# A change to a kernel

A Trainium2 kernel in raw Bass. Each change is traced through the code before it is run; then its result is given, and at the end why.

## The inputs

From the reference program:

~~~python
D_MODEL = 1024
BATCH = 1
SEQ = 512
DEPTH = 2
EPS = 1e-6
MLSTM_HEADS = 4
MLSTM_HEAD_DIM = 128
MLSTM_WIDTH = MLSTM_HEADS * MLSTM_HEAD_DIM
MLSTM_CHUNK = 128
CONV_GROUPS = 4
CONV_CH = D_MODEL // 2
CONV_K = 3
IN0_WIDTH = 4 * MLSTM_WIDTH + 2 * MLSTM_HEADS + 3 * CONV_CH
MIX0_WIDTH = MLSTM_WIDTH + CONV_CH
SB_HEADS = 16
SB_HEAD_DIM = D_MODEL // SB_HEADS
SB_BLOCK = 128
PEER_HEADS = 8
PEER_NKEYS = 128
PEER_EXPERTS = PEER_NKEYS * PEER_NKEYS
PEER_QDIM = 256
PEER_HALF = PEER_QDIM // 2
PEER_TOPK = 16
PEER_TOKEN_BLOCK = 128
kernel_name = "hybrid_mlstm_conv_stickbreak_peer"
_drawn_inputs = setup_inputs
def setup_inputs(seed: int = 0) -> dict:
    key = jax.random.key(seed)
    ks = iter(jax.random.split(key, 40))
    nrm = lambda shape, s: jax.random.normal(next(ks), shape, jnp.float32) * s
    gain = lambda n: 1.0 + 0.02 * jax.random.normal(next(ks), (n,), jnp.float32)
    D = D_MODEL
    inp = {}
    inp["x"] = nrm((BATCH, SEQ, D), 1.0)
    inp["c"] = nrm((BATCH, D), 1.0)
    inp["l0_ada_w"] = nrm((D, 6 * D), 0.2 * D ** -0.5)
    inp["l0_ada_b"] = nrm((6 * D,), 0.01)
    inp["l0_norm_mix"] = gain(D)
    inp["l0_w_in"] = nrm((D, IN0_WIDTH), D ** -0.5)
    inp["l0_b_igate"] = nrm((MLSTM_HEADS,), 0.5)
    inp["l0_b_fgate"] = jnp.linspace(3.0, 6.0, MLSTM_HEADS, dtype=jnp.float32) + nrm((MLSTM_HEADS,), 0.1)
    inp["l0_conv_w"] = nrm((CONV_K, CONV_CH), CONV_K ** -0.5)
    inp["l0_mlstm_norm"] = gain(MLSTM_WIDTH)
    inp["l0_w_out"] = nrm((MIX0_WIDTH, D), MIX0_WIDTH ** -0.5)
    inp["l0_norm_ffn"] = gain(D)
    inp["l0_peer_wq"] = nrm((D, PEER_HEADS * PEER_QDIM), D ** -0.5)
    inp["l0_peer_k1"] = nrm((PEER_NKEYS, PEER_HALF), PEER_HALF ** -0.5)
    inp["l0_peer_k2"] = nrm((PEER_NKEYS, PEER_HALF), PEER_HALF ** -0.5)
    inp["l0_peer_u"] = nrm((PEER_EXPERTS, D), D ** -0.5)
    inp["l0_peer_v"] = nrm((PEER_EXPERTS, D), PEER_HEADS ** -0.5)
    inp["l1_ada_w"] = nrm((D, 6 * D), 0.2 * D ** -0.5)
    inp["l1_ada_b"] = nrm((6 * D,), 0.01)
    inp["l1_norm_mix"] = gain(D)
    inp["l1_w_qkv"] = nrm((D, 3 * D), D ** -0.5)
    inp["l1_q_norm"] = gain(SB_HEAD_DIM)
    inp["l1_k_norm"] = gain(SB_HEAD_DIM)
    inp["l1_w_out"] = nrm((D, D), D ** -0.5)
    inp["l1_norm_ffn"] = gain(D)
    inp["l1_peer_wq"] = nrm((D, PEER_HEADS * PEER_QDIM), D ** -0.5)
    inp["l1_peer_k1"] = nrm((PEER_NKEYS, PEER_HALF), PEER_HALF ** -0.5)
    inp["l1_peer_k2"] = nrm((PEER_NKEYS, PEER_HALF), PEER_HALF ** -0.5)
    inp["l1_peer_u"] = nrm((PEER_EXPERTS, D), D ** -0.5)
    inp["l1_peer_v"] = nrm((PEER_EXPERTS, D), PEER_HEADS ** -0.5)
    return inp
def setup_inputs(seed=0):
    import zlib
    import numpy as np
    out = dict(_drawn_inputs(seed))
    spreads = {}
    factors = {'l0_b_igate': 43.312,
     'l0_mlstm_norm': 2.868,
     'l1_ada_b': 2.75,
     'l1_norm_mix': 3.281,
     'l1_q_norm': 6.577,
     'l1_k_norm': 6.454,
     'l1_norm_ffn': 10.156}
    for name, (base, spread) in spreads.items():
        noise = np.random.default_rng([zlib.crc32(name.encode()), seed]).standard_normal(out[name].shape)
        drawn = base * np.exp(spread * noise) if base else spread * noise
        out[name] = __import__('jax').numpy.asarray(drawn.astype(out[name].dtype))
    for name, factor in factors.items():
        out[name] = (out[name] * factor).astype(out[name].dtype)
    return out
~~~

## The kernel

This version passes the check below. Parts that the changes do not touch are left out, as marked.

~~~python
from contextlib import ExitStack
import concourse.bass as bass
from concourse import mybir
F32 = mybir.dt.float32
F32R = mybir.dt.float32r
BF16 = mybir.dt.bfloat16
U32 = mybir.dt.uint32
ALU = mybir.AluOpType
ACT = mybir.ActivationFunctionType
AX_X = mybir.AxisListType.X
ds = bass.ds
P = 128
SEQ = 512
D = 1024
DC = D // P
EPS = 1e-6
CH = SEQ // P
HEADS = 4
SB_HEADS = 16
HD = D // SB_HEADS
PH = 8
TOPK = 16
NKEYS = 128
GROUP = 8
NGROUP = NKEYS // GROUP
V_TURNS = (NGROUP - 4) // 2
UNIT = 2
U_EARLY, U_GATES = 40, 64
QUAD = 4
LOW_AHEAD = 2
BATCH = 64
NBATCH = SEQ // BATCH
LOWEST = -3.0e38
MASKED = -1.0e30
HEADS_FROM = 13
ADA_FROM = 11
NO_SIGN = 0x7FFFFFFF
N_IN = 29
N_OUT = DC
N_WQ = 2 * PH
N_DENSE = 2 * NKEYS
N_QKV = 3 * DC
IN0 = 0
OUT0 = IN0 + N_IN
# ... lines 45 to 50 left out
N_TILES = DENSE1 + N_DENSE
WQ = (WQ0, WQ1)
DENSE = (DENSE0, DENSE1)
OUTP = (OUT0, OUT1)
RING = 4
LEAD = 3
ADA = 6 * DC
def evacuators():
    dense = "a" * NKEYS + "d" * NKEYS
    layer = "d" * N_OUT + "a" * N_WQ + dense
    return "a" * N_IN + layer + "a" * N_QKV + layer
COUNTS = {"scores": N_WQ, "sc": N_WQ, "ranked": N_WQ, "gate_arg": 1, "gate_exp": 1, "ex": 3, "ex_tp": 3,
# ... lines 63 to 65 left out
NORMS = ("n0", "f0", "n1", "f1")
NORM_COUNTS = {"sq": DC, "acc": DC, "sum": 1, "var": 1, "std": 1, "diag": 2, "rstd": 1, "y": DC, "hi": DC, "lo": DC}
SHIFT = {"n0": (0, 0), "f0": (0, 3 * DC), "n1": (1, 0), "f1": (1, 3 * DC)}
def counted(layer):
    return {name: n * layer for name, n in COUNTS.items()}
def normed(tag, name):
    return NORMS.index(tag) * NORM_COUNTS[name]
EVAC = evacuators()
assert len(EVAC) == N_TILES
def emptied(kind, t):
    return EVAC[:t + 1].count(kind)
def build(nc, stream, x_t, c, ada, ada_b, gains, gate_b, conv_w, mnorm, keys, qk_norm, out_t):
# ... lines 78 to 81 left out
    def sb(name, shape, dt=F32):
        size = mybir.dt.size(dt)
        for n in shape[1:]:
            size *= n
        t = nc.alloc_sbuf_tensor_at(name, shape, dt, offset=place[0])
        place[0] += -(-size // 64) * 64
        assert place[0] <= limit, (name, place[0], limit)
        return t
# ... lines 90 to 101 left out
    mod = sb("mod", [P, 2, ADA])
    adab = sb("adab", [P, 2, ADA])
    gain = sb("gain", [P, 4, DC])
    scol = sb("scol", [P, 4, DC])
    g1p = sb("g1p", [P, 4, DC])
    gateb = sb("gateb", [HEADS, 2])
    convw = sb("convw", [P, HEADS, 3])
    mnormc = sb("mnormc", [P, HEADS])
    qkn = sb("qkn", [P, 2])
    keysT = sb("keysT", [P, 2, 2, NKEYS])
    cvec = sb("cvec", [P, D])
# ... lines 113 to 117 left out
    w_hi = sb("w_hi", [P, RING, D], F32R)
    w_lo = sb("w_lo", [P, RING, D], F32R)
    xT = sb("xT", [P, DC, SEQ])
    h_hi = sb("h_hi", [P, DC, SEQ], F32R)
    h_lo = sb("h_lo", [P, DC, SEQ], F32R)
    arena = place[0]
    KB = 1024
    ada_first = sb("ada_first", [P, 2 * DC, D])
    place[0] = arena + 64 * KB
    sq = sb("sq", [P, 2, SEQ])
    acc = sb("acc", [P, SEQ])
    hw = sb("hw", [P, DC, SEQ])
    place[0] = arena + 64 * KB
    diag = sb("diag", [P, 2, CH, P], F32R)
    assert place[0] <= limit
    place[0] = arena
    qT = sb("qT", [P, HEADS, SEQ])
    kT = sb("kT", [P, HEADS, SEQ])
    vT = sb("vT", [P, HEADS, SEQ])
    oT = sb("oT", [P, HEADS, SEQ])
# ... lines 138 to 140 left out
    chT = sb("chT", [P, HEADS, SEQ])
# ... lines 142 to 211 left out
    g_dram = [nc.dram_tensor(f"g_dram{l}", (NBATCH, P, NKEYS, BATCH), F32, kind="Internal").ap()
              for l in range(2)]
    gel_dram = [nc.dram_tensor(f"gel_dram{l}", (NKEYS, P, SEQ), F32, kind="Internal").ap() for l in range(2)]
    bank = [ctx.enter_context(nc.psum_tensor(f"bank{i}", [P, SEQ], F32)) for i in range(RING)]
    misc = [ctx.enter_context(nc.psum_tensor(f"misc{i}", [P, SEQ], F32)) for i in range(4)]
    sems = {}
    def S(name):
        if name not in sems:
            sems[name] = ctx.enter_context(nc.semaphore(name))
        return sems[name]
    landed = [S(f"landed{i}") for i in range(RING)]
    split_hi, split_lo, tile_done = S("split_hi"), S("split_lo"), S("tile_done")
    emptied_sem = {"a": S("emptied_a"), "d": S("emptied_d")}
    def wait(eng, sem, value):
        if isinstance(value, int) and value <= 0:
            return
        eng.wait_ge(sem, value)
    def zq(h, j, n):
        b = (bank, misc)[h % 2][min(j, 2)]
        return b[:, 0:P] if j == 3 else b[:, n * P:]
    def obank(h):
        return (bank, misc)[h % 2][3]
# ... lines 234 to 237 left out
        def load(i, s):
            sp_.dma_start(raw[:, s, :], stream[ds(i * RING + s, 1), :, :].rearrange("a p n -> p (a n)")
                          ).then_inc(landed[s], 16)
# ... lines 241 to 253 left out
        def link(ins, n=[0]):
            n[0] += 1
            ins.then_inc(S("pool_link"), 1)
            pool.wait_ge(S("pool_link"), n[0])
# ... lines 258 to 277 left out
        def low(t, off=0):
            s = t % RING
            pool.wait_ge(split_hi, t + 1 + off)
            pool.tensor_tensor(w_lo[:, s, :], raw[:, s, :], w_hi[:, s, :].bitcast(F32),
                               ALU.subtract).then_inc(split_lo, 1)
        def lows(first, end):
            wait(pool, split_lo, first)
            rounds = (end - first) // RING
            with pool.Fori(0, rounds) as i:
                for t in range(first, first + RING):
                    low(t, i * RING)
            for t in range(first + rounds * RING, end):
                low(t)
# ... lines 291 to 294 left out
    def _(act):
        def high(t, off=0):
            if t >= N_TILES:
                return
            s = t % RING
            act.wait_ge(landed[s], 16 * (t // RING + 1) + off * (16 // RING))
            wait(act, tile_done, t - RING + 1 + off)
            act.activation(w_hi[:, s, :], raw[:, s, :], ACT.Copy).then_inc(split_hi, 1)
        def link(ins, n=[0]):
            n[0] += 1
            ins.then_inc(S("act_link"), 1)
            act.wait_ge(S("act_link"), n[0])
        def square(tag, k, x_ready):
            act.wait_ge(*x_ready)
            wait(act, S("norm_acc"), normed(tag, "acc") + k - 1)
            act.activation(sq[:, k % 2, :], xT[:, k, :], ACT.Square).then_inc(S("norm_sq"), 1)
        small_in = [(xT[:], x_t), (cvec[:], c.partition_broadcast(P)), (adab[:], ada_b), (gain[:], gains),
                    (gateb[:], gate_b), (convw[:], conv_w), (mnormc[:], mnorm), (keysT[:], keys),
                    (qkn[:], qk_norm)]
        act.dma_start(small_in[0][0], small_in[0][1]).then_inc(S("x_landed"), 16)
        act.dma_start(small_in[1][0], small_in[1][1]).then_inc(S("c_landed"), 16)
        for n in range(4):
            act.dma_start(ada_first[:, 4 * n:4 * n + 4, :],
                          ada[4 * n:4 * n + 4, :, :].rearrange("a p n -> p a n")
                          ).then_inc(S(f"ada_first{n}"), 16)
        for dst, src in small_in[2:]:
            act.dma_start(dst, src).then_inc(S("small_landed"), 16)
        def ada_load(n, off=0):
            wait(act, S("ada_used"), n - 1 + off)
            src = ada[ds(2 * DC + n + off, 1), :, :].rearrange("a p n -> p (a n)")
            act.dma_start(ada_w[:, n % 2, :], src).then_inc(S(f"ada{n % 2}"), 16)
        act.wait_ge(S("const_ready"), 1)
        act.activation(ones_r[:], ones[:], ACT.Copy).then_inc(S("ones_r"), 1)
        act.wait_ge(S("c_landed"), 16)
        act.activation(cvec[:], cvec[:], ACT.Silu).then_inc(S("silu"), 1)
        for k in range(DC):
            square("n0", k, (S("x_landed"), 16))
        for t in range(LEAD):
            high(t)
        ada_load(0)
        ada_load(1)
        def norm(tag):
            l, part = SHIFT[tag]
            act.wait_ge(S("norm_var"), normed(tag, "var") + 1)
            act.activation(root_mean[:], root_mean[:], ACT.Sqrt).then_inc(S("norm_std"), 1)
            for k in range(DC):
                act.wait_ge(S("norm_y"), normed(tag, "y") + k + 1)
                act.activation(h_hi[:, k, :], hw[:, k, :], ACT.Identity, bias=mod[:, l, part + k:part + k + 1]
                               ).then_inc(S("norm_hi"), 1)
        norm("n0")
        def row_log():
            act.wait_ge(S("row_abs"), 1)
            act.preload_act_table_set("natural_log_exp_and_others")
            link(act.activation(t1[:], t1[:], ACT.Exp, scale=-1.0))
            act.activation(t1[:], t1[:], ACT.Ln, bias=1.0).then_inc(S("row_ln"), 1)
        def row_exps():
            act.wait_ge(S("row_m"), 1)
            for k in range(CH):
                mp = small[:, 0, k:k + 1]
                act.activation(iwrow[:, k, :], mrow[:, k, :], ACT.Exp, scale=-1.0, bias=mp)
                act.activation(small[:, 3, k:k + 1], small[:, 1, k:k + 1], ACT.Exp, scale=-1.0, bias=mp)
            act.activation(emrow[:], emrow[:], ACT.Exp, scale=-1.0).then_inc(S("row_exp"), 1)
            act.wait_ge(S("r_tp"), 1)
            for k in range(CH):
                last = act.activation(wrow[:, k, :], rrow[:, k, :], ACT.Exp, bias=small[:, 2, k:k + 1])
            last.then_inc(S("row_w"), 1)
        def head_work(h, step):
            if step == 0:
                act.wait_ge(S("v_tp"), h + 1)
                act.activation(v_nat[:, :, 0:P], misc[3][:].rearrange("p (c n) -> p c n", c=CH),
                               ACT.Copy).then_inc(S("v_nat"), 1)
                act.wait_ge(S("d_arg"), h + 1)
                act.activation(pt[:], pt[:], ACT.Exp, scale=-1.0).then_inc(S("d_exp"), 1)
            elif step == 2:
                act.wait_ge(S("den"), h + 1)
                act.activation(den_w[:, h, :], misc[1][:], ACT.Abs).then_inc(S("den_abs"), 1)
                act.wait_ge(S("hm"), h + 1)
                act.activation(qw[:, h, :], qT[:, h, :], ACT.Square).then_inc(S("hm_sq"), 1)
            elif step == 3:
                act.wait_ge(S("hm_var"), h + 1)
                act.activation(den_w[:, h, :], den_w[:, h, :], ACT.Sqrt).then_inc(S("hm_std"), 1)
        for m in range(N_IN):
            t = IN0 + m
            high(t + LEAD)
            if ADA_FROM <= m < ADA_FROM + 15:
                ada_load(2 * (m - ADA_FROM) + 2)
                ada_load(2 * (m - ADA_FROM) + 3)
            act.wait_ge(tile_done, t + 1)
            b = bank[t % RING]
            e = emptied_sem["a"]
# ... lines 385 to 389 left out
            elif which == 0:
                act.activation(qT[:, k, :], b[:], ACT.Copy, scale=float(P) ** -0.5).then_inc(e, 1)
            elif which == 6:
                act.activation(oT[:, k, :], b[:], ACT.Sigmoid).then_inc(e, 1)
            else:
                act.activation((kT, vT, cbT, ccT, chT)[which - 1][:, k, :], b[:], ACT.Copy).then_inc(e, 1)
            if m == 1:
                row_log()
            if m == 8:
                row_exps()
            if m >= HEADS_FROM:
                head_work(*divmod(m - HEADS_FROM, 4))
        for k in range(HEADS):
            act.wait_ge(S("conv"), k + 1)
            act.activation(h_hi[:, HEADS + k, :], chT[:, k, :], ACT.Copy).then_inc(S("conv_hi"), 1)
        for h in range(HEADS):
            act.wait_ge(S("mix"), h + 1)
            act.activation(h_hi[:, h, :], qT[:, h, :], ACT.Copy).then_inc(S("mix_hi"), 1)
        def projected_out(layer):
            for m in range(N_OUT):
                t = OUTP[layer] + m
                high(t + LEAD)
                square(f"f{layer}", m, (emptied_sem["d"], emptied("d", t)))
        def peer(layer):
            past = counted(layer)
            norm(f"f{layer}")
            def scores_out(m):
                act.wait_ge(S("scores"), past["scores"] + m + 1)
                act.activation(sc[:, m, :, :], misc[m % 2][:].rearrange("p (c n) -> p c n", c=CH),
                               ACT.Copy).then_inc(S("sc"), 1)
            for m in range(N_WQ):
                t = WQ[layer] + m
                high(t + LEAD)
                act.wait_ge(tile_done, t + 1)
                wait(act, S("scores"), past["scores"] + m - 1)
                act.activation(qs[:, m % 2, :], bank[t % RING][:], ACT.Copy
                               ).then_inc(emptied_sem["a"], 1)
                if m:
                    scores_out(m - 1)
# ... lines 429 to 431 left out
            def u_tile(n, off=0):
                t, s = t0 + n, n % 4
                high(t + LEAD, off)
                act.wait_ge(tile_done, t + 1 + off)
                wait(act, stored[s], past["gel_stored"] + 16 * (n // 4) + off * 4)
                act.activation(gel[:, s, :], bank[t % RING][:], ACT.Gelu).then_inc(emptied_sem["a"], 1)
                act.wait_ge(emptied_sem["a"], emptied("a", t) + off)
                act.dma_start(gel_dram[layer][ds(n + off, 1)].rearrange("a p t -> p (a t)"), gel[:, s, :]
                              ).then_inc(stored[s], 16)
# ... lines 441 to 519 left out
        def root(m):
            act.wait_ge(S("qk_var"), m + 1)
            act.activation(qrs[:], qrs[:], ACT.Sqrt).then_inc(S("qk_std"), 1)
        def v_out(k):
            act.wait_ge(S("av_tp"), k + 1)
            act.activation(av[:, :, k * P:(k + 1) * P], misc[k % 2][:].rearrange("p (c n) -> p c n", c=CH),
                           ACT.Copy).then_inc(S("av_out"), 1)
# ... lines 527 to 556 left out
        def stick_highs(h):
            wait(act, S("logw"), CH * h)
            for j in range(CH):
                act.wait_ge(S("sp"), CH * h + j + 1)
                act.activation(sp_hi[:, j, j * P:], sp[:, h % 2, j, j * P:], ACT.Copy
                               ).then_inc(S("sp_hi"), 1)
        def weights(h):
            for j in range(CH):
                act.wait_ge(S("logw"), CH * h + together[j])
                wait(act, S("att_out"), h)
                act.activation(att[:, j, j * P:], zq(h, j, j), ACT.Exp).then_inc(S("att"), 1)
        def mixed(h):
            o = HD * (h % 2)
            act.wait_ge(S("att_out"), h + 1)
            act.activation(h_hi[o:o + HD, h // 2, :], obank(h)[o:o + HD, :], ACT.Copy
                           ).then_inc(S("o_hi"), 1)
# ... lines 573 to 585 left out
        for m in range(DC):
            act.wait_ge(emptied_sem["d"], emptied("d", N_TILES - 1) - DC + m + 1)
            act.dma_start(out_t[:, m, :], xT[:, m, :]).then_inc(S("out_stored"), 16)
    @block.tensor
    def _(pe):
        def tile(t, hi, lo, off=0, ready=None):
            b = bank[t % RING]
            pe.wait_ge(split_lo, t + 1 + off)
            if t >= RING:
                k = EVAC[t - RING]
                pe.wait_ge(emptied_sem[k], emptied(k, t - RING) + off)
            for k in range(DC):
                if ready:
# ... lines 599 to 603 left out
                mm = pe.matmul(b[:], wl, hi(k), start=False, stop=(k == DC - 1))
            mm.then_inc(tile_done, 1)
        def h_tile(t, **kw):
            tile(t, lambda k: h_hi[:, k, :], lambda k: h_lo[:, k, :], **kw)
        def norm(tag):
            pe.wait_ge(S("norm_acc"), normed(tag, "acc") + DC)
            for k in range(CH):
                last = pe.matmul(misc[0][:, k:k + 1], acc[:, k * P:(k + 1) * P], mean[:], start=True, stop=True)
            last.then_inc(S("norm_sum"), 1)
            for n in range(2):
                pe.wait_ge(S("norm_diag"), normed(tag, "diag") + n + 1)
                last = pe.matmul(misc[1][:], ones_r[:], diag[:, n].rearrange("p c t -> p (c t)"), start=(n == 0),
                                 stop=(n == 1))
            last.then_inc(S("norm_rstd"), 1)
        def first_tiles(tag, t0):
            for t in (t0, t0 + 1):
                pe.wait_ge(split_lo, t + 1)
                if t >= RING:
                    pe.wait_ge(emptied_sem[EVAC[t - RING]], emptied(EVAC[t - RING], t - RING))
                for k in range(DC):
                    if t == t0:
                        pe.wait_ge(S("norm_hi"), normed(tag, "hi") + k + 1)
                    w = slice(k * P, (k + 1) * P)
                    pe.matmul(bank[t % RING][:], w_hi[:, t % RING, w], h_hi[:, k, :], start=(k == 0), stop=False)
                    pe.matmul(bank[t % RING][:], w_lo[:, t % RING, w], h_hi[:, k, :], start=False, stop=False)
            for t in (t0, t0 + 1):
                for k in range(DC):
                    if t == t0:
                        pe.wait_ge(S("norm_lo"), normed(tag, "lo") + k + 1)
                    mm = pe.matmul(bank[t % RING][:], w_hi[:, t % RING, k * P:(k + 1) * P], h_lo[:, k, :],
                                   start=False, stop=(k == DC - 1))
                mm.then_inc(tile_done, 1)
        pe.wait_ge(S("const_ready"), 1)
        pe.wait_ge(S("ones_r"), 1)
        norm("n0")
        def head_work(h, step):
            if step == 0:
                wait(pe, S("hm_var"), h)
                for k in range(CH - 1):
                    last = pe.transpose(misc[2][:, k * P:(k + 1) * P], kT[:, h, k * P:(k + 1) * P], ident[:])
                last.then_inc(S("k_tp"), 1)
                for k in range(CH):
                    last = pe.transpose(misc[3][:, k * P:(k + 1) * P], vT[:, h, k * P:(k + 1) * P], ident[:])
                last.then_inc(S("v_tp"), 1)
                pe.matmul(misc[0][:], rowsel[:, h, :], mrow[:], start=True, stop=True).then_inc(S("m_mm"), 1)
                for k in range(CH):
                    c_ = slice(k * P, (k + 1) * P)
                    last = pe.matmul(misc[1][:, c_], kT[:, h, c_], qT[:, h, c_], start=True, stop=True)
                last.then_inc(S("qk_mm"), 1)
            elif step == 1:
                pe.wait_ge(S("kw"), h + 1)
                pe.matmul(misc[2][:], rowsel[:, h, :], iwrow[:], start=True, stop=True
                          ).then_inc(S("iw_mm"), 1)
                pe.wait_ge(S("v_nat"), h + 1)
                pe.wait_ge(S("d_arg"), h + 1)
                for k in range(CH - 1):
                    b = (misc[3], misc[3], misc[0])[k]
                    o = (0, 2 * P, 0)[k]
                    last = pe.matmul(b[:, o:o + 2 * P], k_nat[:, k, :], v_nat[:, k, :], start=True, stop=True)
                last.then_inc(S("state_mm"), 1)
            elif step == 2:
                pe.wait_ge(S("pt"), h + 1)
                pe.wait_ge(S("qw"), h + 1)
                pe.wait_ge(S("state"), h + 1)
                for b, vn, st, done in ((misc[1], lambda k: ones[:], P, "den"),
                                        (misc[2], lambda k: v_nat[:, k, 0:P], 0, "num")):
                    for k in range(CH):
                        c_ = slice(k * P, (k + 1) * P)
                        last = pe.matmul(b[:, c_], vn(k), pt[:, c_], start=True, stop=(k == 0))
                        if k:
                            last = pe.matmul(b[:, c_], state[:, k - 1, st:st + P], qw[:, h, c_],
                                             start=False, stop=True)
                    last.then_inc(S(done), 1)
                pe.matmul(misc[0][:], rowsel[:, h, :], emrow[:], start=True, stop=True
                          ).then_inc(S("em_mm"), 1)
            else:
                pe.wait_ge(S("hm_sq"), h + 1)
                pe.matmul(misc[3][:], ones[:], qw[:, h, :], start=True, stop=True).then_inc(S("hm_ss"), 1)
        for m in range(N_IN):
            if m == 0:
                first_tiles("n0", IN0)
            elif m >= 2:
                h_tile(IN0 + m)
            if m == 5:
                pe.wait_ge(S("row_r"), 1)
                for k in range(CH):
                    last = pe.transpose(misc[0][:, k * HEADS:(k + 1) * HEADS], rrow[:, k, :],
                                        ident[0:HEADS, 0:HEADS])
# ... lines 692 to 702 left out
                last.then_inc(S("w_tp"), 1)
            if m == HEADS_FROM:
                pe.wait_ge(S("cols"), 3)
                pe.wait_ge(emptied_sem["a"], emptied("a", IN0 + 12))
            if m >= HEADS_FROM:
                head_work(*divmod(m - HEADS_FROM, 4))
        def mixed_ready(k):
            if k < HEADS:
                pe.wait_ge(S("mix_lo"), k + 1)
            else:
                pe.wait_ge(S("conv_lo"), k - HEADS + 1)
        for m in range(N_OUT):
            h_tile(OUT0 + m, ready=mixed_ready if m == 0 else None)
        def peer(layer):
            past = counted(layer)
            norm(f"f{layer}")
            def scores(m):
                pe.wait_ge(emptied_sem["a"], emptied("a", WQ[layer] + m))
                wait(pe, S("sc"), past["sc"] + m - 1)
                for k in range(CH):
                    last = pe.matmul(misc[m % 2][:, k * P:(k + 1) * P], qs[:, m % 2, k * P:(k + 1) * P],
                                     keysT[:, layer, m % 2, :], start=True, stop=True)
                last.then_inc(S("scores"), 1)
            for m in range(N_WQ):
                if m == 0:
                    first_tiles(f"f{layer}", WQ[layer])
                elif m >= 2:
                    h_tile(WQ[layer] + m)
                if m:
                    scores(m - 1)
            scores(N_WQ - 1)
            t0 = DENSE[layer]
            for n in range(4):
                h_tile(t0 + n)
            with pe.Fori(0, (U_EARLY - 4) // 4) as i:
                for n in range(4, 8):
                    h_tile(t0 + n, off=i * 4)
            for n in range(3):
                pe.wait_ge(S("ex"), past["ex"] + n + 1)
                for k in range(CH):
                    last = pe.transpose(misc[n][:, k * P:(k + 1) * P],
                                        ex[:, n, k, :, :].rearrange("p h k -> p (h k)"), ident[:])
                last.then_inc(S("ex_tp"), 1)
            with pe.Fori(0, U_GATES // 4) as i:
                for q in range(8):
                    if q % 2 == 0:
                        h_tile(t0 + U_EARLY + q // 2, off=i * 4)
                    pe.wait_ge(S("one"), past["one"] + i * 8 + q + 1)
                    pe.wait_ge(S("g_out"), past["g_out"] + i * 8 + q + 1)
                    for u in range(QUAD):
                        for n in range(2):
                            last = pe.matmul(misc[q % 4][:, u * P:(u + 1) * P], hot[:, q % 2, 0, u, :],
                                             plane[:, q % 2, n, u, :], start=(n == 0), stop=(n == 1))
                    last.then_inc(S("g_mm"), 1)
            for n in range(U_EARLY + U_GATES, NKEYS):
                h_tile(t0 + n)
            def v_tiles(g, i=0, turn=0):
                pe.wait_ge(S("acted"), past["acted"] + GROUP * (g + 1) + (i * 16 if turn else 0))
                for k in range(GROUP):
                    tile(t0 + NKEYS + g * GROUP + k, lambda b: a_hi[:, g % 2, b, :],
                         lambda b: a_lo[:, g % 2, b, :], off=i * 16 if turn else 0)
            v_tiles(0)
            with pe.Fori(0, V_TURNS) as i:
                for half in range(2):
                    v_tiles(1 + half, i, 1)
            for g in range(1 + 2 * V_TURNS, NGROUP):
                v_tiles(g)
        peer(0)
        norm("n1")
        def square_sums(m):
            pe.wait_ge(emptied_sem["a"], emptied("a", QKV1 + m))
            wait(pe, S("qk_var"), m - 1)
            pe.matmul(misc[2 + m % 2][:], halfones[:], qsq[:, m % 2, :], start=True, stop=True
                      ).then_inc(S("qk_ss"), 1)
# ... lines 777 to 842 left out
    def _(dve):
        links = [0]
        def link(ins):
            links[0] += 1
            ins.then_inc(S("dve_link"), 1)
            dve.wait_ge(S("dve_link"), links[0])
        def ada_dot(n, dst, off=0):
            s = n % 2
            dve.wait_ge(S(f"ada{s}"), 16 * (n // 2 + 1) + (off * 8))
            dve.tensor_tensor_reduce(ada_w[:, s, :], ada_w[:, s, :], cvec[:], 1.0, 0.0, ALU.mult, ALU.add,
                                     dst).then_inc(S("ada_used"), 1)
        def columns(n, l, part):
            dve.scalar_tensor_tensor(out=scol[:, n, :], in0=mod[:, l, part + DC:part + 2 * DC], scalar=1.0,
                                     in1=gain[:, n, :], op0=ALU.add, op1=ALU.mult)
        def add_square(tag, k):
            dve.wait_ge(S("norm_sq"), normed(tag, "sq") + k + 1)
            if k == 0:
                dve.tensor_copy(acc[:], sq[:, 0, :]).then_inc(S("norm_acc"), 1)
            else:
                dve.wait_ge(S("norm_acc"), normed(tag, "acc") + k)
                dve.tensor_tensor(acc[:], acc[:], sq[:, k % 2, :], ALU.add).then_inc(S("norm_acc"), 1)
        def root(tag):
            dve.wait_ge(S("norm_sum"), normed(tag, "sum") + 1)
            dve.tensor_scalar(root_mean[:], misc[0][:, 0:CH], EPS, None, ALU.add).then_inc(S("norm_var"), 1)
            dve.wait_ge(S("norm_std"), normed(tag, "std") + 1)
            link(dve.reciprocal(root_mean[:], root_mean[:]))
            wide = [P, CH, P]
            spread = (ident[:].unsqueeze(1).to_broadcast(wide), root_mean[:].unsqueeze(2).to_broadcast(wide))
            dve.tensor_tensor(diag[:, 0], *spread, ALU.mult).then_inc(S("norm_diag"), 1)
            link(dve.tensor_tensor(acc[:].rearrange("p (c t) -> p c t", c=CH), *spread, ALU.mult))
            dve.wait_ge(S("norm_diag"), normed(tag, "diag") + 1)
            dve.tensor_tensor(diag[:, 1], acc[:].rearrange("p (c t) -> p c t", c=CH), diag[:, 0].bitcast(F32),
                              ALU.subtract).then_inc(S("norm_diag"), 1)
            dve.wait_ge(S("norm_rstd"), normed(tag, "rstd") + 1)
        def norm(tag, n):
            l, part = SHIFT[tag]
            for k in range(DC):
                dve.scalar_tensor_tensor(out=hw[:, k, :], in0=xT[:, k, :], scalar=scol[:, n, k:k + 1], in1=misc[1][:],
                                         op0=ALU.mult, op1=ALU.mult).then_inc(S("norm_y"), 1)
            for k in range(DC):
                dve.wait_ge(S("norm_y"), normed(tag, "y") + k + 1)
                dve.wait_ge(S("norm_hi"), normed(tag, "hi") + k + 1)
                dve.scalar_tensor_tensor(out=h_lo[:, k, :], in0=hw[:, k, :], scalar=mod[:, l, part + k:part + k + 1],
                                         in1=h_hi[:, k, :].bitcast(F32), op0=ALU.add, op1=ALU.subtract
                                         ).then_inc(S("norm_lo"), 1)
        def x_update(t, m, n, off=0):
            dve.wait_ge(tile_done, t + 1 + off)
            if emptied("d", t) > DC:
                dve.wait_ge(emptied_sem["d"], emptied("d", t) - DC + off)
            dve.scalar_tensor_tensor(out=xT[:, m, :], in0=bank[t % RING][:], scalar=g1p[:, n, m:m + 1],
                                     in1=xT[:, m, :], op0=ALU.mult, op1=ALU.add
                                     ).then_inc(emptied_sem["d"], 1)
        dve.wait_ge(S("silu"), 1)
        for k in range(DC):
            add_square("n0", k)
        for n in range(2 * DC):
            if n % 4 == 0:
                dve.wait_ge(S(f"ada_first{n // 4}"), 16)
            last = dve.tensor_tensor_reduce(ada_first[:, n, :], ada_first[:, n, :], cvec[:], 1.0, 0.0,
                                            ALU.mult, ALU.add, mod[:, 0, n:n + 1])
        link(last)
        dve.wait_ge(S("small_landed"), 16 * 7)
        link(dve.tensor_tensor(mod[:, 0, 0:2 * DC], mod[:, 0, 0:2 * DC], adab[:, 0, 0:2 * DC], ALU.add))
        columns(0, 0, 0)
        dve.wait_ge(S("x_landed"), 16)
        link(dve.tensor_scalar(qkn[:, 0:1], qkn[:, 0:1], float(HD) ** -0.5, None, ALU.mult))
        root("n0")
        norm("n0", 0)
        dve.wait_ge(emptied_sem["a"], 1)
        dve.tensor_scalar(li[:], li[:], gateb[:, 0:1], None, ALU.add)
        link(dve.tensor_scalar(lf[:], lf[:], gateb[:, 1:2], None, ALU.add))
        dve.tensor_scalar(t1[:].bitcast(U32), lf[:].bitcast(U32), NO_SIGN, None, ALU.bitwise_and
                          ).then_inc(S("row_abs"), 1)
        H = P // 2
# ... lines 917 to 921 left out
        link(dve.scalar_tensor_tensor(out=scanb[:, 0, :, H:], in0=lf[:], scalar=0.0, in1=t1[:],
                                      op0=ALU.min, op1=ALU.subtract))
        def scan(buf, op):
            for n in range(7):
                a, b, w = n % 2, (n + 1) % 2, 1 << n
                link(dve.tensor_tensor(buf[:, b, :, H:], buf[:, a, :, H:], buf[:, a, :, H - w:H + P - w], op))
# ... lines 928 to 952 left out
        def by_chunk(ap):
            return ap.rearrange("p (c n) -> p c n", c=CH)
        def head_work(h, step):
            w0, w1, w2, hm = pt[:], qw[:, h, :], den_w[:, h, :], qT[:, h, :]
            if step == 0:
                dve.wait_ge(S("k_tp"), h + 1)
                for k in range(CH - 1):
                    last = dve.tensor_scalar(k_nat[:, k, :], misc[2][:, k * P:(k + 1) * P],
                                             gcols[:, 1, k, h:h + 1], None, ALU.mult)
                last.then_inc(S("kw"), 1)
                dve.wait_ge(S("m_mm"), h + 1)
                link(dve.tensor_tensor(by_chunk(w0), by_chunk(misc[0][:]),
                                       gcols[:, 0, :, h:h + 1].to_broadcast([P, CH, P]), ALU.subtract))
                dve.tensor_scalar(w0, w0, 0.0, None, ALU.max).then_inc(S("d_arg"), 1)
                dve.wait_ge(S("d_exp"), h + 1)
                dve.wait_ge(S("qk_mm"), h + 1)
                link(dve.tensor_tensor(w0, w0, misc[1][:], ALU.mult))
                dve.tensor_tensor(by_chunk(w0), by_chunk(w0), causal[:].unsqueeze(1).to_broadcast([P, CH, P]),
                                  ALU.mult).then_inc(S("pt"), 1)
            elif step == 1:
                dve.wait_ge(S("iw_mm"), h + 1)
                dve.tensor_tensor(w1, qT[:, h, :], misc[2][:], ALU.mult).then_inc(S("qw"), 1)
                dve.wait_ge(S("state_mm"), h + 1)
                link(dve.tensor_copy(state[:, 0, :], misc[3][:, 0:2 * P]))
                for k in range(1, CH - 1):
                    src = misc[3][:, 2 * P:] if k == 1 else misc[0][:, 0:2 * P]
                    last = dve.scalar_tensor_tensor(out=state[:, k, :], in0=state[:, k - 1, :],
                                                    scalar=decay_b[:, h, k:k + 1], in1=src, op0=ALU.mult,
                                                    op1=ALU.add)
                    if k < CH - 2:
                        link(last)
                last.then_inc(S("state"), 1)
            elif step == 2:
                dve.wait_ge(S("den_abs"), h + 1)
                dve.wait_ge(S("em_mm"), h + 1)
                link(dve.tensor_tensor(w2, w2, misc[0][:], ALU.max))
                link(dve.reciprocal(w2, w2))
                dve.wait_ge(S("num"), h + 1)
                dve.tensor_tensor(hm, misc[2][:], w2, ALU.mult).then_inc(S("hm"), 1)
            else:
                dve.wait_ge(S("hm"), h + 1)
                dve.wait_ge(S("hm_ss"), h + 1)
                dve.tensor_scalar(w2, misc[3][:], 1.0 / P, EPS, ALU.mult, ALU.add).then_inc(S("hm_var"), 1)
                dve.wait_ge(S("hm_std"), h + 1)
                link(dve.reciprocal(w2, w2))
                link(dve.tensor_tensor(hm, hm, w2, ALU.mult))
        def convolve(k):
            dve.wait_ge(emptied_sem["a"], 22 + k)
            u, y = ccT[:, k, :], chT[:, k, :]
            link(dve.tensor_tensor(u, ccT[:, k, :], chT[:, k, :], ALU.mult))
            link(dve.tensor_scalar(y, u, convw[:, k, 2:3], None, ALU.mult))
            for n in (1, 2):
                link(dve.scalar_tensor_tensor(out=chT[:, k, n:], in0=ccT[:, k, 0:SEQ - n],
                                              scalar=convw[:, k, 2 - n:3 - n], in1=chT[:, k, n:],
                                              op0=ALU.mult, op1=ALU.add))
            dve.tensor_tensor(y, y, cbT[:, k, :], ALU.mult).then_inc(S("conv"), 1)
        for m in range(ADA_FROM, N_IN):
            if m < ADA_FROM + 16:
                for n in (2 * (m - ADA_FROM), 2 * (m - ADA_FROM) + 1):
                    ada_dot(n, mod[:, 0, 2 * DC + n:2 * DC + n + 1])
            if m >= HEADS_FROM:
                head_work(*divmod(m - HEADS_FROM, 4))
            if m >= N_IN - HEADS:
                convolve(m - N_IN + HEADS)
        dve.wait_ge(S("ada_used"), 4 * DC)
        link(dve.tensor_tensor(mod[:, 0, 2 * DC:], mod[:, 0, 2 * DC:], adab[:, 0, 2 * DC:], ALU.add))
        dve.tensor_scalar(g1p[:, 0, :], mod[:, 0, 2 * DC:3 * DC], 1.0, None, ALU.add)
        dve.tensor_scalar(g1p[:, 1, :], mod[:, 0, 5 * DC:6 * DC], 1.0, None, ALU.add)
        columns(1, 0, 3 * DC)
        dve.wait_ge(emptied_sem["a"], N_IN)
        for h in range(HEADS):
            dve.scalar_tensor_tensor(out=qT[:, h, :], in0=qT[:, h, :], scalar=mnormc[:, h:h + 1],
                                     in1=oT[:, h, :], op0=ALU.mult, op1=ALU.mult).then_inc(S("mix"), 1)
        for k in range(HEADS):
            dve.wait_ge(S("conv_hi"), k + 1)
            dve.tensor_tensor(h_lo[:, HEADS + k, :], chT[:, k, :], h_hi[:, HEADS + k, :].bitcast(F32),
                              ALU.subtract).then_inc(S("conv_lo"), 1)
        for h in range(HEADS):
            dve.wait_ge(S("mix"), h + 1)
            dve.wait_ge(S("mix_hi"), h + 1)
            dve.tensor_tensor(h_lo[:, h, :], qT[:, h, :], h_hi[:, h, :].bitcast(F32), ALU.subtract
                              ).then_inc(S("mix_lo"), 1)
        def output(layer):
            for m in range(N_OUT):
                x_update(OUTP[layer] + m, m, 2 * layer)
                if m:
                    add_square(f"f{layer}", m - 1)
            add_square(f"f{layer}", N_OUT - 1)
            root(f"f{layer}")
# ... lines 1042 to 1044 left out
            def step(instructions):
                for ins in instructions:
                    last = ins()
                link(last)
# ... lines 1049 to 1102 left out
            def low(t, off):
                s = t % RING
                dve.wait_ge(split_hi, t + 1 + off)
                dve.tensor_tensor(w_lo[:, s, :], raw[:, s, :], w_hi[:, s, :].bitcast(F32),
                                  ALU.subtract).then_inc(split_lo, 1)
# ... lines 1108 to 1196 left out
        def stick_lows(h):
            for j in range(CH):
                dve.wait_ge(S("sp_hi"), CH * h + j + 1)
                dve.tensor_tensor(sp_lo[:, j, j * P:], sp[:, h % 2, j, j * P:], sp_hi[:, j, j * P:].bitcast(F32),
                                  ALU.subtract).then_inc(S("sp_lo"), 1)
        def mixed_low(h):
            o = HD * (h % 2)
            dve.wait_ge(S("o_hi"), h + 1)
            dve.tensor_tensor(h_lo[o:o + HD, h // 2, :], obank(h)[o:o + HD, :],
                              h_hi[o:o + HD, h // 2, :].bitcast(F32), ALU.subtract).then_inc(S("o_lo"), 1)
# ... lines 1207 to 1219 left out
def kernel(**inputs):
# ... lines 1221 to 1224 left out
    def tiles(w):
        return w.reshape(DC, P, -1, P).transpose(2, 1, 0, 3).reshape(-1, P, D)
    def expert_tiles(u, v):
        ut = u.reshape(P, NKEYS, DC, P).transpose(1, 3, 2, 0).reshape(NGROUP, GROUP, P, D)
        vt = v.reshape(P, NGROUP, GROUP, DC, P).transpose(1, 3, 0, 2, 4).reshape(NGROUP, DC, P, D)
        return [ut.reshape(-1, P, D), vt.reshape(-1, P, D)]
    def col(v, n=D):
        return v.reshape(n // P, P).T
    w_in = a["l0_w_in"]
    W = HEADS * P
# ... lines 1235 to 1257 left out
    args = [nc.dram_tensor(k + "_dram", v.shape, F32, kind="ExternalInput").ap() for k, v in data.items()]
    out_t = nc.dram_tensor("out_dram", (P, DC, SEQ), F32, kind="ExternalOutput").ap()
# ... lines 1260 to 1263 left out
~~~

## The check

Each version is built for the chip and then run in the instruction-level simulator with its race detector on. The run must end, and the outputs must be finite and agree with the reference within bounds. A version can fail by a data race, a semaphore race, a deadlock, NaN or inf, wrong values, a read of memory that it has not written, or a refusal by the build. The simulator fills memory that was never written with NaN and refuses most reads of bytes that still belong to an earlier tile.

## Change 1, to the kernel above

~~~diff
--- before.py
+++ after.py
@@ -122,7 +122,7 @@
     h_lo = sb("h_lo", [P, DC, SEQ], F32R)
     arena = place[0]
     KB = 1024
-    ada_first = sb("ada_first", [P, 2 * DC, D])
+    ada_first = sb("ada_first", [P, DC, 2, D])
     place[0] = arena + 64 * KB
     sq = sb("sq", [P, 2, SEQ])
     acc = sb("acc", [P, SEQ])
@@ -313,12 +313,11 @@
                     (qkn[:], qk_norm)]
         act.dma_start(small_in[0][0], small_in[0][1]).then_inc(S("x_landed"), 16)
         act.dma_start(small_in[1][0], small_in[1][1]).then_inc(S("c_landed"), 16)
-        for n in range(4):
-            act.dma_start(ada_first[:, 4 * n:4 * n + 4, :],
-                          ada[4 * n:4 * n + 4, :, :].rearrange("a p n -> p a n")
-                          ).then_inc(S(f"ada_first{n}"), 16)
         for dst, src in small_in[2:]:
             act.dma_start(dst, src).then_inc(S("small_landed"), 16)
+        for k in range(DC):
+            act.dma_start(ada_first[:, k, :, :], ada[0:2 * DC].rearrange("(s k) p n -> k p s n", s=2)[k]
+                          ).then_inc(S(f"ada_first{k}"), 16)
         def ada_load(n, off=0):
             wait(act, S("ada_used"), n - 1 + off)
             src = ada[ds(2 * DC + n + off, 1), :, :].rearrange("a p n -> p (a n)")
@@ -329,7 +328,7 @@
         act.activation(cvec[:], cvec[:], ACT.Silu).then_inc(S("silu"), 1)
         for k in range(DC):
             square("n0", k, (S("x_landed"), 16))
-        for t in range(LEAD):
+        for t in range(RING):
             high(t)
         ada_load(0)
         ada_load(1)
@@ -375,7 +374,8 @@
                 act.activation(den_w[:, h, :], den_w[:, h, :], ACT.Sqrt).then_inc(S("hm_std"), 1)
         for m in range(N_IN):
             t = IN0 + m
-            high(t + LEAD)
+            if m:
+                high(t + LEAD)
             if ADA_FROM <= m < ADA_FROM + 15:
                 ada_load(2 * (m - ADA_FROM) + 2)
                 ada_load(2 * (m - ADA_FROM) + 3)
@@ -397,18 +397,24 @@
                 row_log()
             if m == 8:
                 row_exps()
-            if m >= HEADS_FROM:
+            if HEADS_FROM <= m < N_IN - 1:
                 head_work(*divmod(m - HEADS_FROM, 4))
+        def mixed(h):
+            act.wait_ge(S("mix"), h + 1)
+            act.activation(h_hi[:, h, :], qT[:, h, :], ACT.Copy).then_inc(S("mix_hi"), 1)
+        high(OUT0 + LEAD)
         for k in range(HEADS):
             act.wait_ge(S("conv"), k + 1)
             act.activation(h_hi[:, HEADS + k, :], chT[:, k, :], ACT.Copy).then_inc(S("conv_hi"), 1)
-        for h in range(HEADS):
-            act.wait_ge(S("mix"), h + 1)
-            act.activation(h_hi[:, h, :], qT[:, h, :], ACT.Copy).then_inc(S("mix_hi"), 1)
+        for h in range(HEADS - 1):
+            mixed(h)
+        head_work(HEADS - 1, 3)
+        mixed(HEADS - 1)
         def projected_out(layer):
             for m in range(N_OUT):
                 t = OUTP[layer] + m
-                high(t + LEAD)
+                if m or layer:
+                    high(t + LEAD)
                 square(f"f{layer}", m, (emptied_sem["d"], emptied("d", t)))
         def peer(layer):
             past = counted(layer)
@@ -615,24 +621,41 @@
                 last = pe.matmul(misc[1][:], ones_r[:], diag[:, n].rearrange("p c t -> p (c t)"), start=(n == 0),
                                  stop=(n == 1))
             last.then_inc(S("norm_rstd"), 1)
+        def begin(t):
+            pe.wait_ge(split_lo, t + 1)
+            if t >= RING:
+                pe.wait_ge(emptied_sem[EVAC[t - RING]], emptied(EVAC[t - RING], t - RING))
+        def highs(t, k, first):
+            w = slice(k * P, (k + 1) * P)
+            pe.matmul(bank[t % RING][:], w_hi[:, t % RING, w], h_hi[:, k, :], start=first, stop=False)
+            pe.matmul(bank[t % RING][:], w_lo[:, t % RING, w], h_hi[:, k, :], start=False, stop=False)
+        def lows(t, k, last):
+            mm = pe.matmul(bank[t % RING][:], w_hi[:, t % RING, k * P:(k + 1) * P], h_lo[:, k, :], start=False,
+                           stop=last)
+            if last:
+                mm.then_inc(tile_done, 1)
         def first_tiles(tag, t0):
             for t in (t0, t0 + 1):
-                pe.wait_ge(split_lo, t + 1)
-                if t >= RING:
-                    pe.wait_ge(emptied_sem[EVAC[t - RING]], emptied(EVAC[t - RING], t - RING))
+                begin(t)
                 for k in range(DC):
                     if t == t0:
                         pe.wait_ge(S("norm_hi"), normed(tag, "hi") + k + 1)
-                    w = slice(k * P, (k + 1) * P)
-                    pe.matmul(bank[t % RING][:], w_hi[:, t % RING, w], h_hi[:, k, :], start=(k == 0), stop=False)
-                    pe.matmul(bank[t % RING][:], w_lo[:, t % RING, w], h_hi[:, k, :], start=False, stop=False)
+                    highs(t, k, k == 0)
             for t in (t0, t0 + 1):
                 for k in range(DC):
                     if t == t0:
                         pe.wait_ge(S("norm_lo"), normed(tag, "lo") + k + 1)
-                    mm = pe.matmul(bank[t % RING][:], w_hi[:, t % RING, k * P:(k + 1) * P], h_lo[:, k, :],
-                                   start=False, stop=(k == DC - 1))
-                mm.then_inc(tile_done, 1)
+                    lows(t, k, k == DC - 1)
+        def ring_by_rows(t0, ks, hi_ready, lo_ready):
+            for n, k in enumerate(ks):
+                hi_ready(k)
+                for t in range(t0, t0 + RING):
+                    if n == 0:
+                        begin(t)
+                    highs(t, k, n == 0)
+                lo_ready(k)
+                for t in range(t0, t0 + RING):
+                    lows(t, k, n == DC - 1)
         pe.wait_ge(S("const_ready"), 1)
         pe.wait_ge(S("ones_r"), 1)
         norm("n0")
@@ -681,8 +704,9 @@
                 pe.matmul(misc[3][:], ones[:], qw[:, h, :], start=True, stop=True).then_inc(S("hm_ss"), 1)
         for m in range(N_IN):
             if m == 0:
-                first_tiles("n0", IN0)
-            elif m >= 2:
+                ring_by_rows(IN0, range(DC), lambda k: pe.wait_ge(S("norm_hi"), normed("n0", "hi") + k + 1),
+                             lambda k: pe.wait_ge(S("norm_lo"), normed("n0", "lo") + k + 1))
+            elif m >= RING:
                 h_tile(IN0 + m)
             if m == 5:
                 pe.wait_ge(S("row_r"), 1)
@@ -706,13 +730,19 @@
                 pe.wait_ge(emptied_sem["a"], emptied("a", IN0 + 12))
             if m >= HEADS_FROM:
                 head_work(*divmod(m - HEADS_FROM, 4))
-        def mixed_ready(k):
+        def mixed_high(k):
+            if k < HEADS:
+                pe.wait_ge(S("mix_hi"), k + 1)
+            else:
+                pe.wait_ge(S("conv_hi"), k - HEADS + 1)
+        def mixed_low(k):
             if k < HEADS:
                 pe.wait_ge(S("mix_lo"), k + 1)
             else:
                 pe.wait_ge(S("conv_lo"), k - HEADS + 1)
-        for m in range(N_OUT):
-            h_tile(OUT0 + m, ready=mixed_ready if m == 0 else None)
+        ring_by_rows(OUT0, [*range(HEADS, DC), *range(HEADS)], mixed_high, mixed_low)
+        for m in range(RING, N_OUT):
+            h_tile(OUT0 + m)
         def peer(layer):
             past = counted(layer)
             norm(f"f{layer}")
@@ -895,19 +925,30 @@
         dve.wait_ge(S("silu"), 1)
         for k in range(DC):
             add_square("n0", k)
-        for n in range(2 * DC):
-            if n % 4 == 0:
-                dve.wait_ge(S(f"ada_first{n // 4}"), 16)
-            last = dve.tensor_tensor_reduce(ada_first[:, n, :], ada_first[:, n, :], cvec[:], 1.0, 0.0,
-                                            ALU.mult, ALU.add, mod[:, 0, n:n + 1])
-        link(last)
         dve.wait_ge(S("small_landed"), 16 * 7)
-        link(dve.tensor_tensor(mod[:, 0, 0:2 * DC], mod[:, 0, 0:2 * DC], adab[:, 0, 0:2 * DC], ALU.add))
-        columns(0, 0, 0)
-        dve.wait_ge(S("x_landed"), 16)
         link(dve.tensor_scalar(qkn[:, 0:1], qkn[:, 0:1], float(HD) ** -0.5, None, ALU.mult))
         root("n0")
-        norm("n0", 0)
+        def first_low(k):
+            dve.wait_ge(S("norm_hi"), normed("n0", "hi") + k + 1)
+            dve.scalar_tensor_tensor(out=h_lo[:, k, :], in0=hw[:, k, :], scalar=mod[:, 0, k:k + 1],
+                                     in1=h_hi[:, k, :].bitcast(F32), op0=ALU.add, op1=ALU.subtract
+                                     ).then_inc(S("norm_lo"), 1)
+        for k in range(DC):
+            dve.wait_ge(S(f"ada_first{k}"), 16)
+            for n in range(2):
+                last = dve.tensor_tensor_reduce(ada_first[:, k, n, :], ada_first[:, k, n, :], cvec[:], 1.0, 0.0,
+                                                ALU.mult, ALU.add, mod[:, 0, n * DC + k:n * DC + k + 1])
+            link(last)
+            dve.tensor_tensor(mod[:, 0, k:k + 1], mod[:, 0, k:k + 1], adab[:, 0, k:k + 1], ALU.add)
+            link(dve.tensor_tensor(mod[:, 0, DC + k:DC + k + 1], mod[:, 0, DC + k:DC + k + 1],
+                                   adab[:, 0, DC + k:DC + k + 1], ALU.add))
+            link(dve.scalar_tensor_tensor(out=scol[:, 0, k:k + 1], in0=mod[:, 0, DC + k:DC + k + 1], scalar=1.0,
+                                          in1=gain[:, 0, k:k + 1], op0=ALU.add, op1=ALU.mult))
+            dve.scalar_tensor_tensor(out=hw[:, k, :], in0=xT[:, k, :], scalar=scol[:, 0, k:k + 1], in1=misc[1][:],
+                                     op0=ALU.mult, op1=ALU.mult).then_inc(S("norm_y"), 1)
+            if k:
+                first_low(k - 1)
+        first_low(DC - 1)
         dve.wait_ge(emptied_sem["a"], 1)
         dve.tensor_scalar(li[:], li[:], gateb[:, 0:1], None, ALU.add)
         link(dve.tensor_scalar(lf[:], lf[:], gateb[:, 1:2], None, ALU.add))
@@ -993,9 +1034,25 @@
                 dve.wait_ge(S("hm"), h + 1)
                 dve.wait_ge(S("hm_ss"), h + 1)
                 dve.tensor_scalar(w2, misc[3][:], 1.0 / P, EPS, ALU.mult, ALU.add).then_inc(S("hm_var"), 1)
+                if h == HEADS - 1:
+                    for k in range(HEADS):
+                        dve.wait_ge(S("conv_hi"), k + 1)
+                        dve.tensor_tensor(h_lo[:, HEADS + k, :], chT[:, k, :], h_hi[:, HEADS + k, :].bitcast(F32),
+                                          ALU.subtract).then_inc(S("conv_lo"), 1)
+                    for k in range(HEADS - 1):
+                        mix_low(k)
                 dve.wait_ge(S("hm_std"), h + 1)
                 link(dve.reciprocal(w2, w2))
                 link(dve.tensor_tensor(hm, hm, w2, ALU.mult))
+        def mix(h):
+            dve.wait_ge(emptied_sem["a"], N_IN - HEADS + h + 1)
+            dve.scalar_tensor_tensor(out=qT[:, h, :], in0=qT[:, h, :], scalar=mnormc[:, h:h + 1],
+                                     in1=oT[:, h, :], op0=ALU.mult, op1=ALU.mult).then_inc(S("mix"), 1)
+        def mix_low(h):
+            dve.wait_ge(S("mix"), h + 1)
+            dve.wait_ge(S("mix_hi"), h + 1)
+            dve.tensor_tensor(h_lo[:, h, :], qT[:, h, :], h_hi[:, h, :].bitcast(F32), ALU.subtract
+                              ).then_inc(S("mix_lo"), 1)
         def convolve(k):
             dve.wait_ge(emptied_sem["a"], 22 + k)
             u, y = ccT[:, k, :], chT[:, k, :]
@@ -1010,28 +1067,19 @@
             if m < ADA_FROM + 16:
                 for n in (2 * (m - ADA_FROM), 2 * (m - ADA_FROM) + 1):
                     ada_dot(n, mod[:, 0, 2 * DC + n:2 * DC + n + 1])
+            if N_IN - HEADS < m:
+                mix(m - N_IN + HEADS - 1)
             if m >= HEADS_FROM:
                 head_work(*divmod(m - HEADS_FROM, 4))
-            if m >= N_IN - HEADS:
-                convolve(m - N_IN + HEADS)
+            if 22 <= m < 22 + HEADS:
+                convolve(m - 22)
+        mix(HEADS - 1)
+        mix_low(HEADS - 1)
         dve.wait_ge(S("ada_used"), 4 * DC)
         link(dve.tensor_tensor(mod[:, 0, 2 * DC:], mod[:, 0, 2 * DC:], adab[:, 0, 2 * DC:], ALU.add))
         dve.tensor_scalar(g1p[:, 0, :], mod[:, 0, 2 * DC:3 * DC], 1.0, None, ALU.add)
         dve.tensor_scalar(g1p[:, 1, :], mod[:, 0, 5 * DC:6 * DC], 1.0, None, ALU.add)
         columns(1, 0, 3 * DC)
-        dve.wait_ge(emptied_sem["a"], N_IN)
-        for h in range(HEADS):
-            dve.scalar_tensor_tensor(out=qT[:, h, :], in0=qT[:, h, :], scalar=mnormc[:, h:h + 1],
-                                     in1=oT[:, h, :], op0=ALU.mult, op1=ALU.mult).then_inc(S("mix"), 1)
-        for k in range(HEADS):
-            dve.wait_ge(S("conv_hi"), k + 1)
-            dve.tensor_tensor(h_lo[:, HEADS + k, :], chT[:, k, :], h_hi[:, HEADS + k, :].bitcast(F32),
-                              ALU.subtract).then_inc(S("conv_lo"), 1)
-        for h in range(HEADS):
-            dve.wait_ge(S("mix"), h + 1)
-            dve.wait_ge(S("mix_hi"), h + 1)
-            dve.tensor_tensor(h_lo[:, h, :], qT[:, h, :], h_hi[:, h, :].bitcast(F32), ALU.subtract
-                              ).then_inc(S("mix_lo"), 1)
         def output(layer):
             for m in range(N_OUT):
                 x_update(OUTP[layer] + m, m, 2 * layer)
~~~

### Trace

1. Hunks in order.
 - `ada_first` becomes `[P, DC, 2, D]`, 64 KB per partition as before.
 - ACT issues the small loads first, then eight DMAs, each on its own `ada_first{k}` semaphore.
 - ACT splits `RING` tiles early and skips `high` at m=0.
 - ACT moves `head_work(3, 3)` after the loop and splits `mixed`; `high(OUT0 + LEAD)` moves ahead of the conv copies.
 - PE gets `begin`, `highs`, `lows`, `ring_by_rows`; tiles 0..3 and 29..32 run row by row over four banks.
 - DVE fuses ada dots, columns, hw and h_lo per k.
 - DVE puts the conv_lo subtractions and mix_low(0..2) inside `head_work(3, 3)`.
 - DVE runs mix(0..2) at m=26..28 and convolve at m=22..25, with mix(3) and mix_low(3) after the loop.
 - DVE drops the old block of mix, conv_lo and mix_lo that stood between `columns(1, 0, 3 * DC)` and `output`.

2. The ada loads. `rearrange("(s k) p n -> k p s n", s=2)[k]` gives `[P, 2, D]`, with s=0 row k and s=1 row 8+k. The destination is `ada_first[:, k, :, :]`, partitions in dim 0, contiguous 4 KB rows. The dot writes `mod[:, 0, n * DC + k]`, so n=0 is the shift and n=1 the scale, as before. Each of the eight semaphores gets one increment of 16 and one wait for 16. `small_landed` still counts seven DMAs. This agrees.

3. The fused DVE loop, k=0. Two dots, `link(last)`; a shift add, unlinked; the scale add, linked; scol, linked; then hw, which increments `norm_y`. Does the unlinked shift add reach ACT's `bias=mod[:, l, part + k...]` unordered? The linked scale add follows it on the DVE, which the Trainium skill describes as a strict FIFO engine, and the link waits for that later instruction before hw issues. `first_low(k-1)` dropped its own `norm_y` wait, but `norm_hi` is incremented by an ACT instruction issued after ACT's wait on `norm_y`. At k=7 the same holds, and `first_low(7)` follows the loop. The removed `x_landed` wait is covered: `add_square` waited on `norm_sq`, whose ACT squares waited on `x_landed`. `misc[1]` is covered by the `norm_rstd` wait in `root`.

4. PE, tiles 0..3. `begin(0..3)` needs `split_lo` 1..4, and ACT now issues `high(0..3)` before `norm("n0")`. Each tile opens its bank with `first` at n=0 only; four tiles use banks 0..3, so no second `start` falls in an open group. `tile_done` rises to 1, 2, 3, 4 in t order at n=7. ACT m=0 waits for `tile_done` 1; m=1 `high(4)` waits for 1. Could ACT wait on something PE holds back? PE needs `norm_hi` 1..8 and `norm_lo` 1..8; ACT produces the former before its m loop and DVE the latter before its wait on `emptied_a`. No cycle. PE resumes `h_tile` at m=4, waiting for tile 0's evacuation.

5. The tail of layer 0's first part. Evacuation order puts `ch` k at tile 21+k and `o` k at 25+k, as the waits `22 + k` and `N_IN - HEADS + h + 1` = 26+h assume; the lines choosing `which` are left out, but the passing `convolve` wait fixes the former. DVE m=22 runs convolve(0) after `emptied_a` 22; m=25 runs convolve(3) after 25. At m=26, mix(0) waits for 26, which ACT's m=25 evacuation supplies before its head work. At m=28, mix(2) waits for 28, supplied at ACT m=27.

6. Deadlock question at the end: DVE `head_work(3, 3)` increments `hm_var` to 4, then waits on `conv_hi` 1..4 and `mix_hi` 1..3. ACT after m=28 runs `high(32)` (needs `tile_done` 29, already waited for), the conv copies (`conv` 1..4, given by m=25), mixed(0..2) (`mix` 3, given at m=28), then the Sqrt on `hm_var` 4. DVE then passes `hm_std`, does mix(3), and ACT mixed(3) follows. All of it closes.

7. Overwrites of `h_hi` and `h_lo`: tile 28 still reads them. ACT's conv copies come after its `act.wait_ge(tile_done, t + 1)` at 29, and DVE's h_lo writes come after `conv_hi` or `mix_hi`. Ordered.

8. PE, tiles 29..32, k order 4..7, 0..3. `begin(32)` needs `split_lo` 33, hence `high(32)`, which ACT issues before the conv copies; and the evacuation of tile 28, done earlier. The last k is 3, with `mix_lo` 4, from mix_low(3).

9. The removed block and what its waits covered. DVE now runs:
 `dve.tensor_scalar(g1p[:, 0, :], mod[:, 0, 2 * DC:3 * DC], 1.0, None, ALU.add)`, the second g1p write, `columns(1, 0, 3 * DC)`, and then `output(0)`, whose first instruction is `x_update(29, 0, 0)`. That reads `scalar=g1p[:, n, m:m + 1]`, i.e. `g1p[:, 0, 0:1]`. Which wait says the g1p write has completed? None of the three writers carries an increment; neither does `columns`.

10. Candidates for step 9. `x_update` waits `tile_done` 30. Tile 29's last input from DVE is `mix_lo` 4, from mix_low(3), issued before the g1p writes, so `tile_done` 30 proves nothing about them. The second wait is guarded by `if emptied("d", t) > DC`; `emptied("d", 29)` is 1, so it is skipped. The link on the `mod` add is also before the writes. For m=1, `x_update` again has only `tile_done` 31; the first wait that covers g1p is `add_square("f0", 0)`, via `norm_sq` and `emptied_d` 1, after two reads.

11. Was it covered before? In the old text the mix instructions followed g1p, and `dve.wait_ge(S("mix"), h + 1)` waited for a later DVE instruction, so g1p was complete. Moving the block removed that.

12. Does same-engine program order suffice? The Trainium skill's VectorE page says no: the DRAIN does not make a same-engine read-after-write safe, and a per-partition scalar is the measured stale case. It also says one intervening DVE op removed the staleness in that measurement; two stand here, so silicon might read well. The check, however, uses a race detector, and the kernel waits on its own DVE semaphore even across eight intervening instructions (`emptied("d", t) - DC`). An unordered write and read remain.

13. Weighing: the waits elsewhere are satisfiable, shapes and values agree, and bank use is disjoint. The one fault is the unordered g1p write against the scalar read in the first `x_update` instructions, present on every schedule because no semaphore links them. Forecast: a data race on `g1p`.

Verdict before the run: it fails with a data race (chance of passing: 10 in 100).

### Result

The version failed with a data race.

~~~text
RaceCondition: Single-core race (core 0)
READ(g1p_65) without proper synchronization with prior op WRITE(g1p_65) which is DVE instruction #293, but this READ is only synchronized with DVE instructions through #292.
Prior Instruction I-13801 : DVE TensorScalarPtr wait:S[dve_link]>=103 out=[dt.float32@g1p_65_set:[[32, 128], [1, 8]]] in=[dt.float32@mod_61_set+16:[[96, 128], [1, 8]], 1] op0=AluOpType.add reverse0=False op1=AluOpType.bypass reverse1=False apply_transpose=False is_tensor_scalar_addr=False is_scalar_tensor_tensor=False is_tensor_tensor_scan=False negate_second_output=False 
Current Instruction I-13805 : DVE TensorScalarPtr wait:S[tile_done]>=30 out=[dt.float32@xT_78_set:[[4096, 128], [1, 512]]] in=[dt.float32@bank1_set:[[512, 128], [1, 512]], dt.float32@g1p_65_set:[[32, 128], [1, 1]], dt.float32@xT_78_set:[[4096, 128], [1, 512]]] op0=AluOpType.mult reverse0=False op1=AluOpType.add reverse1=False apply_transpose=False is_tensor_scalar_addr=False is_scalar_tensor_tensor=True is_tensor_tensor_scan=False negate_second_output=False  update:S[emptied_d]++1
~~~

## Trying a fix

Steps 9 to 11 found this: I-13801, DVE #293, is the first `g1p` write; I-13805, waiting on `tile_done` 30, is `x_update(29, 0, 0)`. Coverage stops at #292, the linked `mod` add. Linking the second `g1p` write covers both writes.

~~~diff
--- before.py
+++ after.py
@@ -1079,5 +1079,5 @@
         link(dve.tensor_tensor(mod[:, 0, 2 * DC:], mod[:, 0, 2 * DC:], adab[:, 0, 2 * DC:], ALU.add))
         dve.tensor_scalar(g1p[:, 0, :], mod[:, 0, 2 * DC:3 * DC], 1.0, None, ALU.add)
-        dve.tensor_scalar(g1p[:, 1, :], mod[:, 0, 5 * DC:6 * DC], 1.0, None, ALU.add)
+        link(dve.tensor_scalar(g1p[:, 1, :], mod[:, 0, 5 * DC:6 * DC], 1.0, None, ALU.add))
         columns(1, 0, 3 * DC)
         def output(layer):
~~~

The new wait follows both `g1p` writes in DVE order, so every `x_update` read comes after them. `links[0]` counts the extra link, and its wait needs only DVE progress, so no cycle arises. The `scol` write of `columns` is covered later by the links in `root`. What remains is a left-out user of the link count, or a second race among the rearranged loads, rows and mixes. Both look unlikely. Chance of passing: 88 in 100.

The patched version passed the check.

The pass confirms that the link closes the `g1p` race and that the extra count upset no left-out use of the links, which the forecast had left open; the patched version was not run on a chip. The patch cures the fault and keeps the whole change. It adds one wait: `columns(1, 0, 3 * DC)`, which does not read `g1p`, now issues only after it.

## Why change 1 failed

The rule comes from the message and the Trainium skill's VectorE page: on the DVE, same-engine order alone does not make a read-after-write safe. Before the change, the `mix` waits in the moved block proved later DVE instructions complete.

On a chip harm is unlikely: the skill's measurement found that one intervening DVE op removed the stale read, and two stand here. Chip behaviour: not run.

The trace in hindsight. Steps 9 to 11 decided it. Two statements are false. Step 9, "None of the three writers": `g1p` has two writers there; `columns` writes `scol`. Step 12, "eight intervening instructions (`emptied("d", t) - DC`)": that wait targets the `x_update` eight earlier, so seven `x_update` instructions stand between. Neither changes the cause. The result bears out what step 12 says of the check: the detector does not accept program order on one engine here. Step 5 leaned on left-out lines for the evacuation order, as it said. Steps 6 to 8 found no other fault; the patched version, which keeps those lines, passed.

To carry over. When a change moves a block of same-engine instructions that contains semaphore waits, list the earlier writes which those waits happened to prove complete, and check that each later read of them still has a wait that covers it.
